# A change to a kernel

A Trainium2 kernel in raw Bass. Each change is traced through the code before it is run; then its result is given, and at the end why.

## The inputs

From the reference program:

~~~python
D_MODEL = 1024
BATCH = 1
SEQ = 512
DEPTH = 1
N_MEM = 256
CONV_CH = D_MODEL
CONV_WIDTH = 31
N_HEADS = 8
HEAD_DIM = D_MODEL // N_HEADS
ATTN_W = N_HEADS * HEAD_DIM
IDX_HEADS = 8
IDX_DIM = 64
TOPK_MAX = 256
Q_BLOCK = 128
X_HEADS = 4
X_HEAD_DIM = 128
X_W = X_HEADS * X_HEAD_DIM
D_FF = 4 * D_MODEL
EPS = 1e-6
IN_SIZES = (CONV_CH, CONV_CH, ATTN_W, ATTN_W, ATTN_W, IDX_HEADS * IDX_DIM, IDX_DIM, IDX_HEADS, D_MODEL, D_MODEL)
IN_WIDTH = sum(IN_SIZES)
ML_HEADS = 4
ML_QK = 64
ML_V = 128
ML_CONV = 4
ML_CHUNK = 64
MLA_HEADS = 8
MLA_NOPE = 64
MLA_ROPE = 32
MLA_V = 64
MLA_Q_RANK = 256
MLA_KV_RANK = 128
ROPE_THETA = 10000.0
D_FF_2 = 4 * D_MODEL
ML_WIDTH = ML_HEADS * ML_V
MLA_WIDTH = MLA_HEADS * MLA_V
MIX_WIDTH = ML_WIDTH + MLA_WIDTH
QK_COLS = 2 * ML_HEADS * ML_QK
GATE_COLS = 2 * ML_HEADS
IN_WIDTH_2 = QK_COLS + 2 * ML_WIDTH + GATE_COLS + MLA_Q_RANK + MLA_KV_RANK + MLA_ROPE
_drawn_inputs = setup_inputs
def setup_inputs(seed=0):
    out = dict(first_inputs(seed))
    for name, value in second_inputs(seed + 1).items():
        if name != "x":
            out[name + "_2"] = value
    return out
def setup_inputs(seed=0):
    import zlib
    import numpy as np
    out = dict(_drawn_inputs(seed))
    spreads = {}
    factors = {'norm_mix_g': 3.359,
     'b_gate': 8.0,
     'conv_ln_g': 5.128,
     'conv_ln_b': 5.342,
     'norm_x_g': 8.0,
     'norm_mem_g': 8.0,
     'conv_b_2': 15.195,
     'q_norm_2': 7.379,
     'kv_norm_2': 2.695,
     'norm_ffn_g': 4.187,
     'ml_head_norm_2': 7.511}
    for name, (base, spread) in spreads.items():
        noise = np.random.default_rng([zlib.crc32(name.encode()), seed]).standard_normal(out[name].shape)
        drawn = base * np.exp(spread * noise) if base else spread * noise
        out[name] = jnp.asarray(drawn.astype(out[name].dtype))
    for name, factor in factors.items():
        out[name] = (out[name] * factor).astype(out[name].dtype)
    return out
~~~

## The kernel

This version passes the check below. Parts that the changes do not touch are left out, as marked.

~~~python
from contextlib import ExitStack
import numpy as np
import concourse.bass as bass
from concourse import mybir
ALU = mybir.AluOpType
ACT = mybir.ActivationFunctionType
AX = mybir.AxisListType
F32 = mybir.dt.float32
F32R = mybir.dt.float32r
I32 = mybir.dt.int32
P = 128
D = 1024
KB = D // P
T = 512
# ... lines 15 to 22 left out
IDX_DIM = 64
# ... lines 24 to 44 left out
CH = {}
_n = 0
for _name, _count in STAGES:
    CH[_name] = _n
# ... lines 49 to 86 left out
gains_ready gate_step gated gates_done gates_late gates_turned gcols_done hg_hi hg_ready ki_split kr_moved
kv_keys_done kv_odd kv_values_done late_landed ln_added ln_hi ln_inv ln_root ln_scaled ln_silu ln_squared ln_sum
logits_ready mean2 mem_added mem_scaled mem_squared mix_added mix_hi mix_ready ml_conv ml_decay ml_den ml_diag
# ... lines 90 to 100 left out
BESIDE_DONE = {2: 0, 4: 1, 6: 2, 9: 3, 15: 4, 21: 5, 27: 6}
BESIDE_BANK = 7
CONV_AT = {0: 0, 5: 1}
SILU_AT = {4: (0, 2), 10: (1, 3)}
KEYS_AT = {0: (1,), 4: (2, 3), 8: (4, 5), 10: (6, 7)}
GATES_AT = 1
EARLY_GATES = 13
CONV_LATE = 2
CONV_EARLY = KB - CONV_LATE
TAPS_A_UNIT = 2
LN_ADD_AT = {4: 1, 8: 2, 12: 3, 16: 4, 20: 5, 24: 6, 31: 7}
LN_VAR_AFTER = 2
MEM_SCALE_AT = 26
def program(nc, stream, xT, memT, cols_in, consts_in, pos_in, out):
    with ExitStack() as ctx:
        def sem(name):
            return ctx.enter_context(nc.semaphore(name))
        def at(name, shape, offset, dt=F32):
            return nc.alloc_sbuf_tensor_at(name, shape, dt, offset=offset)
        W0, A0, B0, C0 = 2048, 34816, 67584, 101376
        G0, H0, QK0, BIAS0, KX0, TMP0, CON0 = 134144, 166912, 183296, 191488, 199680, 207872, 220160
        w_hi = at("w_hi", [P, RING, 1024], W0, F32R)
        w_raw = at("w_raw", [P, RING, 1024], W0 + 16384)
        w_lo = at("w_lo", [P, RING, 1024], W0 + 16384, F32R)
        a_hi = at("a_hi", [P, KB, T], A0, F32R)
        a_lo = at("a_lo", [P, KB, T], A0 + 16384, F32R)
        b_hi = at("b_hi", [P, KB, T], B0, F32R)
        b_lo = at("b_lo", [P, KB, T], B0 + 17408, F32R)
        c_hi = at("c_hi", [P, KB, T], C0, F32R)
        c_lo = at("c_lo", [P, KB, T], C0 + 16384, F32R)
        conv_in = at("conv_in", [P, KB, PAD + T], B0)
        conv_io = at("conv_io", [P, KB, T], B0 + 17408)
        gate_c = at("gate_c", [P, KB, T], G0)
        gate_a = at("gate_a", [P, KB, T], G0 + 16384)
        res = at("res", [P, KB, T], H0)
        values = at("values", [P, TB, D], H0)
        qT = at("qT", [P, 2, T], QK0)
        kT = at("kT", [P, 2, T], QK0 + 4096)
        rstd = at("rstd", [P, T], QK0)
        ssq = at("ssq", [P, T], QK0 + 2048)
        sq = at("sq", [P, 2, T], QK0 + 4096)
        bias = at("bias", [P, TB, T], BIAS0)
        kxT = at("kxT", [P, XH, M], KX0)
        vx = at("vx", [P, MB, XH * P], KX0 + 4096)
        probs = at("probs", [P, 2, T], TMP0 + 4096)
        probsT = at("probsT", [P, 2, T], TMP0 + 8192)
        cols = at("cols", [P, NCOLS], CON0)
        consts = at("consts", [P, NCONST], CON0 + 1792)
        small0 = CON0 + 1792 + NCONST * 4
        top8 = at("top8", [P, 3, 8], small0)
        wiT = at("wiT", [P, TB, IDX_HEADS], small0 + 96)
        rowmax = at("rowmax", [P, 2], small0 + 224)
        negmax = at("negmax", [P, 2], small0 + 256)
        rowsum = at("rowsum", [P, 2], small0 + 288)
        rowinv = at("rowinv", [P, 4], small0 + 320)
        g2g = at("g2g", [P, KB], small0 + 352)
        rtcol = at("rtcol", [P, TB], small0 + 448)
        gcols = at("gcols", [P, 2, TB, ML_HEADS], small0 + 2528)
        fcols = at("fcols", [P, TB, ML_HEADS], small0 + 2656)
        mcol = at("mcol", [P, 4, TB], small0 + 2720)
        ncol = at("ncol", [P, TB], small0 + 2784)
        spread = at("spread", [P, TB, P], TMP0 + 8192)
        x_raw = at("x_raw", [P, KB, T], G0)
        xu_hi = at("xu_hi", [P, KB, T], C0, F32R)
        xu_lo = at("xu_lo", [P, KB, T], C0 + 16384, F32R)
        mem_raw = at("mem_raw", [P, KB, M], G0 + 16384)
        mem_sq = at("mem_sq", [P, KB, M], G0 + 24576)
        mem_hi = at("mem_hi", [P, KB, M], B0 + 17408, F32R)
        mem_lo = at("mem_lo", [P, KB, M], B0 + 25600, F32R)
        mem_rstd = at("mem_rstd", [P, M + MB], TMP0)
# ... lines 171 to 177 stand in the diff
        ln_rstd = at("ln_rstd", [P, T], small0 + 480)
        ln_sq = at("ln_sq", [P, KB, T], B0)
        qxT = at("qxT", [P, XH, T], G0)
        xo_hi = at("xo_hi", [P, XH, T], C0, F32R)
        xo_lo = at("xo_lo", [P, XH, T], C0 + 16384, F32R)
        ff_t = at("ff_t", [P, 2, T], TMP0)
        ff_f = at("ff_f", [P, 2, T], TMP0 + 4096)
        ssq_g = at("ssq_g", [P, T], TMP0 + 8192)
        sq_g = at("sq_g", [P, T], TMP0 + 10240)
        cq_sq = at("cq_sq", [P, 3, T], TMP0)
        cq_rstd = at("cq_rstd", [P, 2, T], TMP0 + 6144)
        cq = at("cq", [P, 3, T], C0)
        cn_hi = at("cn_hi", [P, 3, T], TMP0, F32R)
        cn_lo = at("cn_lo", [P, 3, T], C0 + 24576, F32R)
        ogate = at("ogate", [P, ML_HEADS, T], C0 + 16384)
        qk_in = at("qk_in", [P, 4, ML_TAPS - 1 + T], G0)
        qk_ml = at("qk_ml", [P, 4, T], G0 + 8256)
        q_ml = [at(f"q_ml{h}", [P, T], o) for h, o in enumerate((G0, G0 + 4128, G0 + 2080, G0 + 6208))]
        v_ml = at("v_ml", [P, TB, ML_HEADS, ML_V + 1], G0 + 16448)
        v_mla = [at(f"v_mla{i}", [P, TB // 2, MLA_HEADS * MLA_V], o) for i, o in enumerate((B0 + 22528, G0 + 24704))]
        qh = at("qh", [P, MLA_HEADS, T], BIAS0)
        kh = at("kh", [P, MLA_HEADS, T], C0)
        gt = at("gt", [P, 6, T], B0)
        ropet = at("ropet", [P, 2, T], G0 + 24704)
        angle = at("angle", [P, 2, T], G0)
        rot = at("rot", [P, 2, T], B0 + 22528)
        krT = at("krT", [P, T], B0 + 26624)
        posi = at("posi", [P, T], G0 + 4096, I32)
        qrot = at("qrot", [P, 2, T], B0 + 28672)
        sT = at("sT", [P, 2, T], TMP0)
        decay = at("decay", [P, 2, T], B0 + 12288)
        negm_diag = at("negm_diag", [P, TB, P], B0 + 16384)
        mrow = at("mrow", [P, T], B0 + 18432)
        ml_square = at("ml_square", [P, T], B0 + 20480)
        ml_rows = at("ml_rows", [P, TB, P], C0 + 24576)
        hml = at("hml", [P, 2, T], QK0 + 4096)
        mix_hi = [a_hi[:, k, :] for k in range(KB)]
        mix_lo = [a_lo[:, k, :] for k in range(KB)]
        for k, hi, lo in ((4, B0 + 28672, B0 + 30720), (0, B0 + 2048, B0 + 4096), (5, C0 + 26624, C0 + 28672),
                          (6, C0 + 30720, B0 + 10240), (1, G0 + 28800, B0 + 26624)):
            mix_hi[k] = at(f"mix_hi{k}", [P, T], hi, F32R)[:, :]
            mix_lo[k] = at(f"mix_lo{k}", [P, T], lo, F32R)[:, :]
        o_rows = [at(f"o_rows{p}", [P, TB, P], o) for p, o in enumerate((C0 + 26624, C0, C0 + 4096, C0 + 8192))]
        mixed = at("mixed", [P, KB, T], C0)
        ffy = at("ffy", [P, KB, T], C0 + 16384)
        y_out = at("y_out", [P, KB, T], G0)
        m_rows = nc.dram_tensor("m_rows", [ML_HEADS, T], F32, kind="Internal").ap()
        def col(name, i=0, n=1, p0=0, p1=P):
            return cols[p0:p1, COL[name] + i:COL[name] + i + n]
        def con(name, n, i=0, p0=0, p1=P):
            return consts[p0:p1, CON[name] + i:CON[name] + i + n]
        ident = con("ident", P)
        ones = con("ones", P)
        eps = con("misc", 1, EPS_COL)
        ps = [ctx.enter_context(nc.psum_tensor(f"bank{i}", [P, 512], F32)) for i in range(8)]
        STAT = 4
        raw_landed = [sem(f"raw_landed{i}") for i in range(RING)]
        w_hi_done = sem("w_hi_done")
        w_lo_done = sem("w_lo_done")
        chunk_done = sem("chunk_done")
        evac_act = sem("evac_act")
        evac_dve = sem("evac_dve")
        cols_landed = sem("cols_landed")
        consts_landed = sem("consts_landed")
        mem_landed = sem("mem_landed")
        x_landed = [sem(f"x_landed{i}") for i in range(RING)]
        x_again = sem("x_landed_again")
        out_landed = sem("out_landed")
        sems = {n: sem(n) for n in SEMAPHORES.split()}
        block = ctx.enter_context(nc.Block())
# ... lines 248 to 276 left out
        def _(sp):
            for j, pieces in enumerate(((0, 1), (2,), (3,), ())):
# ... lines 279 to 283 left out
            with sp.Fori(1, CHUNKS // RING) as i:
                for j in range(RING):
                    sp.wait_ge(chunk_done, RING * i + j - (RING - 1))
# ... lines 287 to 297 left out
        def _(pool):
            nc.gpsimd.memset(conv_in[:, :, 0:PAD], 0.0).then_inc(sems["pad_zeroed"], 1)
            def remainder(c, j):
                pool.wait_ge(w_hi_done, c + 1)
                nc.gpsimd.tensor_tensor(w_lo[:, j, :], w_raw[:, j, :], w_hi[:, j, :].bitcast(F32),
                                        ALU.subtract).then_inc(w_lo_done, 1)
            last = CH["FF2"] // RING
            mix = CH["WO"] // RING
            spare = slice(NOPE + ROPE, P)
# ... lines 307 to 333 left out
            def ml_lo(h):
# ... lines 335 to 337 left out
                nc.gpsimd.tensor_tensor(mix_lo[h], hml[:, h % 2, :], mix_hi[h].bitcast(F32), ALU.subtract
# ... lines 339 to 371 left out
        def _(pe):
            def mm(o, l, r, start=True, stop=True):
                return nc.tensor.matmul(o, l, r, start=start, stop=stop)
            def three(o, wh, wl, xh, xl, start, stop):
                mm(o, wh, xh, start, False)
                mm(o, wh, xl, False, False)
                return mm(o, wl, xh, False, stop)
# ... lines 379 to 383 left out
            def chunk(c, slot, o, bank, hi, lo, width=T, ready=None, base=0, first=None, ks=range(KB)):
# ... lines 385 to 388 left out
                for k in ks:
                    if ready is not None:
                        pe.wait_ge(ready, base + k + 1)
                    m = three(ps[bank][:, 0:width], w_slot(w_hi, slot, k), w_slot(w_lo, slot, k),
                              hi[:, k, 0:width], lo[:, k, 0:width], k == 0, k == KB - 1)
                if ks[-1] == KB - 1:
                    m.then_inc(chunk_done, 1)
# ... lines 396 to 406 left out
            def token_major(c0, o0, blocks, hi, lo, ready=None, base=0, beside=None):
                for t in range(RING):
# ... lines 409 to 412 left out
                    for b in range(blocks):
                        if t == 0:
                            bank_free(o0 + b)
                        for kk in range(2):
# ... lines 417 to 422 left out
                            mm(o, xh, wh, k == 0, False)
                            mm(o, xh, wl, False, False)
                            m = mm(o, xl, wh, False, k == KB - 1)
                        if t == RING - 1 and b < blocks - 1:
                            m.then_inc(sems["rows_done"], 1)
                    m.then_inc(chunk_done, 1)
            def stat(n, bank, parts, width=T):
                for k, (s, v, part) in enumerate(parts):
                    if s is not None:
                        pe.wait_ge(s, v)
                    m = mm(ps[bank][:, 0:width], ones, part, k == 0, k == len(parts) - 1)
                m.then_inc(sems["stat_ready"], 1)
            def token_scales(squares, src, n, part=None, last=None):
                if part in (None, 0):
# ... lines 437 to 439 left out
                    for tb in range(TB):
                        b = slice(tb * P, (tb + 1) * P)
                        m = mm(ps[STAT][:, tb:tb + 1], src[:, b], ones[:, 0:1], True, last is None)
                        if last is not None:
                            m = mm(ps[STAT][:, tb:tb + 1], last[1][:, b], ones[:, 0:1], False, True)
                    m.then_inc(sems["stat_ready"], 1)
                if part in (None, 1):
                    pe.wait_ge(sems["spread_done"], n)
                    for tb in range(TB):
                        m = mm(ps[5][:, tb * P:(tb + 1) * P], ones, spread[:, tb, :])
                    m.then_inc(sems["scales_ready"], 1)
            def attend(G0, n_heads, score, value, hook=None):
# ... lines 452 to 457 left out
                def turn(n):
# ... lines 459 to 462 left out
                    for kb in range(keys_of(G, qb) // P):
                        r = slice(kb * P, (kb + 1) * P)
                        m = nc.tensor.transpose(turned_bank(U)[:, r], probs[:, U % 2, r], ident)
                    m.then_inc(sems["pT_ready"], 1)
                def values_out(n):
                    U, G, qb = 4 * G0 + n, G0 + n // 4, n % 4
                    pe.wait_ge(sems["pT_copied"], U + 1)
                    if qb == 0 and G > 0:
                        pe.wait_ge(sems["o_ready"], G)
                    nk = keys_of(G, qb) // P
                    for kb in range(nk):
                        m = mm(out_of(G)[0][:, qb * P:(qb + 1) * P], value(G, kb),
                               probsT[:, U % 2, kb * P:(kb + 1) * P], kb == 0, kb == nk - 1)
                    m.then_inc(sems["pv_done"], 1)
                scores(0)
                scores(1)
                for n in range(n_units):
                    if n + 2 < n_units:
                        scores(n + 2)
                    if hook is not None:
                        hook(n)
                    turn(n)
                    if n >= 1:
                        values_out(n - 1)
                values_out(n_units - 1)
            def x_scales(part, when):
                def beside(t):
                    if t == when:
                        if part == 0:
                            pe.wait_ge(consts_landed, 16)
                        token_scales((sems["squares_added"], KB - 1), x_sq[:, 0, :], 1, part)
                return beside
            token_major(CH["V"], O["V"], TB, xu_hi, xu_lo, sems["start_ready"], 0, x_scales(0, 3))
            token_major(CH["V"] + 4, O["V"] + 4, TB, xu_hi, xu_lo, beside=x_scales(1, 0))
            stage("QI", 4, a_hi, a_lo, T, sems["start_ready"], KB)
            pe.wait_ge(sems["qi_split"], 2)
            stage("KI", 1, a_hi, a_lo)
            pe.wait_ge(sems["mem_added"], 3)
            mm(ps[4][:, 0:M], ones, mem_sq[:, 0, :])
            for b in range(MB):
                m = mm(ps[4][:, M + b:M + b + 1], mem_sq[:, 0, b * P:(b + 1) * P], ones[:, 0:1])
            m.then_inc(sems["stat_ready"], 1)
            pe.wait_ge(evac_act, O["KI"] + 1)
            pe.wait_ge(sems["stat_root"], 1)
            for tb in range(TB):
                m = nc.tensor.transpose(ps[5][:, tb * IDX_HEADS:(tb + 1) * IDX_HEADS],
                                        wi_rows[0:IDX_HEADS, tb * P:(tb + 1) * P],
                                        ident[0:IDX_HEADS, 0:IDX_HEADS])
            m.then_inc(sems["wi_turned"], 1)
            def mem_keys(j, part):
                c, o = CH["MK"] + j, O["MK"] + j
                ks = (range(0, 3), range(3, 6), range(6, 8))[part]
                chunk(c, c % RING, o, o % RING, mem_hi, mem_lo, M, sems["start_ready"] if j == 0 else None, 2 * KB,
                      ks=ks)
            def mem_values(t, b):
                c, o = CH["MV"] + t, O["MV"] + b
                if b == 0:
                    pe.wait_ge(w_lo_done, c + 1)
                if t == 0:
                    bank_free(o)
                for kk in range(2):
                    k = 2 * t + kk
                    xh, xl = mem_hi[:, k, b * P:(b + 1) * P], mem_lo[:, k, b * P:(b + 1) * P]
                    wh, wl = w_slot(w_hi, c % RING, kk, T), w_slot(w_lo, c % RING, kk, T)
                    mm(ps[o % RING][:, :], xh, wh, k == 0, False)
                    mm(ps[o % RING][:, :], xh, wl, False, False)
                    m = mm(ps[o % RING][:, :], xl, wh, False, k == KB - 1)
                if t == RING - 1 and b < MB - 1:
                    m.then_inc(sems["rows_done"], 1)
                elif b == MB - 1:
# ... lines 533 to 547 stand in the diff
                    mem_values(n // 3 - 4, n % 3)
            stage("C", 16, a_hi, a_lo)
            stage("G", EARLY_GATES // RING * RING, a_hi, a_lo)
            for j in range(EARLY_GATES // RING * RING, EARLY_GATES):
                chunk(CH["G"] + j, (CH["G"] + j) % RING, O["G"] + j, (O["G"] + j) % RING, a_hi, a_lo)
            def qk_chunk(n, ks=range(KB)):
                c, o = CH["ATT"] + n, O["ATT"] + n
                if ks[0] == 0:
                    pe.wait_ge(evac_act, o - 1 if n >= 2 else O["ATT"])
                chunk(c, c % RING, None, n % 2, a_hi, a_lo, ks=ks)
            def dsa_score(G, qb, o):
                pe.wait_ge(evac_act, O["ATT"] + 2 * G + 2)
                return mm(o, qT[:, G % 2, qb * P:(qb + 1) * P], kT[:, G % 2, 0:(qb + 1) * P])
            def dsa_hook(n):
                filler, ks = (n - 2) // 2, range(4 * (n % 2), 4 * (n % 2) + 4)
                if filler >= 0:
                    qk_chunk(4 + filler, ks)
            for n in range(4):
                qk_chunk(n)
            pe.wait_ge(sems["conv_done"], CONV_EARLY)
            attend(DSA_G, HEADS, dsa_score,
                   lambda G, kb: values[:, kb, G * P:(G + 1) * P], dsa_hook)
            def ln_total(n):
                pe.wait_ge(sems["ln_added"], (KB - 1) * n)
                mm(ps[STAT][:, :], ones, ln_rstd[:, :]).then_inc(sems["ln_sum"], 1)
            pe.wait_ge(evac_act, DVE_FROM)
            ln_total(1)
            for j in range(KB):
                c, o = CH["AO"] + j, O["AO"] + j
                chunk(c, c % RING, o, o % RING, c_hi, c_lo, ready=sems["o_ready"] if j == 0 else None)
                if j == LN_VAR_AFTER:
                    ln_total(2)
            stage("CO", KB, b_hi, b_lo, ready=sems["convact_ready"])
            stage("MX", KB, a_hi, a_lo, ready=sems["mix_ready"])
            def xq_chunk(h, ks=range(KB)):
                if ks[0] == 0:
                    last = O["QX"] + (h - RING if h < XH - 1 else 0)
                    pe.wait_ge(evac_dve, last + 1 - DVE_FROM)
                chunk(CH["QX"] + h, (CH["QX"] + h) % RING, None, (3, 0, 1, 3)[h], b_hi, b_lo,
                      ready=sems["hg_ready"] if h == 0 else None, ks=ks)
            def x_hook(n):
                if n in X_FILLED:
                    quarter = 2 * 4 + X_FILLED.index(n)
                    xq_chunk(quarter // 4, range(2 * (quarter % 4), 2 * (quarter % 4) + 2))
            xq_chunk(0)
            stat(2, STAT, [(sems["ssq_added"], KB, ssq[:, :])])
            xq_chunk(1)
            def x_score(G, qb, o):
                h = G - X_G
                pe.wait_ge(evac_dve, O["QX"] + h + 1 - DVE_FROM)
                if h == 0 and qb < 2:
                    pe.wait_ge(sems["stat_root"], 3)
                return mm(o, qxT[:, h, qb * P:(qb + 1) * P], kxT[:, h, :])
            attend(X_G, XH, x_score, lambda G, kb: vx[:, kb, (G - X_G) * P:(G - X_G + 1) * P], x_hook)
            for j in range(XH):
                c = CH["OX"] + j
                pe.wait_ge(w_lo_done, c + 1)
                for r in range(2):
                    o = O["OX"] + 2 * j + r
                    bank_free(o)
                    for k in range(XH):
                        if j == 0 and r == 0:
                            pe.wait_ge(sems["o_ready"], X_G + k + 1)
                        m = three(ps[o % RING][:, :], w_slot(w_hi, c % RING, r * XH + k),
                                  w_slot(w_lo, c % RING, r * XH + k), xo_hi[:, k, :], xo_lo[:, k, :],
                                  k == 0, k == XH - 1)
                    if r == 0:
                        m.then_inc(sems["ox_first"], 1)
                m.then_inc(chunk_done, 1)
            def feed_forward(name, s, hset, norm):
# ... lines 618 to 649 left out
            for t in range(2):
# ... lines 651 to 663 left out
                m.then_inc(chunk_done, 1)
# ... lines 665 to 673 left out
            for j in range(TB):
# ... lines 675 to 679 left out
                m.then_inc(chunk_done if j == TB - 1 else sems["kv_values_done"], 1)
            chunk(CH["OA"], CH["OA"] % RING, O["OA"], O["OA"] % RING, a_hi, a_lo)
            def turn_gates():
                pe.wait_ge(evac_dve, O["VM"] - DVE_FROM)
                pe.wait_ge(sems["gates_done"], 1)
                for tb in range(TB):
                    for i, row in enumerate((0, 3)):
# ... lines 687 to 690 left out
            def values_step(tb, k):
# ... lines 692 to 696 left out
                bank = ps[BESIDE_BANK][:, :]
                xh, xl = a_hi[:, k, tb * P:(tb + 1) * P], a_lo[:, k, tb * P:(tb + 1) * P]
                wh, wl = w_slot(w_hi, c % RING, k % 2, T), w_slot(w_lo, c % RING, k % 2, T)
                mm(bank, xh, wh, k == 0, False)
                mm(bank, xh, wl, False, False)
                m = mm(bank, xl, wh, False, k == KB - 1)
                if tb == TB - 1 and k % 2 == 1:
                    m.then_inc(chunk_done, 1)
# ... lines 705 to 720 left out
            def ml_step(h, st):
                if 3 <= st < 3 + TB:
# ... lines 723 to 729 left out
                    mm(shared[:, 0:T - jb * P], qk_ml[:, 2 + h // 2, jb * P:(jb + 1) * P],
                       q_ml[h][:, jb * P:T]).then_inc(sems["ml_s"], 1)
                if 4 <= st < 4 + TB:
# ... lines 733 to 741 left out
                    for qb in range(jb, TB):
                        m = mm(ml_block(qb, ML_V + 1), part[:, (qb - jb) * P:(qb - jb + 1) * P], v_ml[:, jb, h, :],
# ... lines 744 to 756 left out
            def mla_score(G, qb, o):
# ... lines 758 to 761 left out
                return mm(o, qh[:, h, qb * P:(qb + 1) * P], kh[:, h, 0:(qb + 1) * P])
# ... lines 763 to 767 left out
            def latent_turn(n):
                pe.wait_ge(sems["p_ready"], U0 + n + 1)
                pe.wait_ge(sems["pT_copied"], U0 + n)
                for kb in range(n % 4 + 1):
                    r = slice(kb * P, (kb + 1) * P)
                    m = nc.tensor.transpose(ps[6][:, r], probs[:, n % 2, r], ident)
                m.then_inc(sems["pT_ready"], 1)
            def latent_values(n):
# ... lines 776 to 781 left out
                for kb in range(nk):
                    m = mm(ps[2][:, 0:MLA_V], probsT[:, n % 2, kb * P:(kb + 1) * P],
# ... lines 784 to 804 left out
            def wo_step(j, i):
# ... lines 806 to 820 left out
                if i == KB - 1:
                    m.then_inc(chunk_done, 1)
# ... lines 823 to 831 left out
            def norm_pre_mlp(k):
                pe.wait_ge(sems["res_sq"], 4 * KB + k + 1)
                mm(ps[STAT][:, :], ones, sq[:, k % 2, :], k == 0, k == KB - 1).then_inc(sems["post_summed"], 1)
# ... lines 835 to 838 left out
        def _(act):
            A = nc.scalar
            rounded = [0]
            def round_chunk(c, slot, turn):
                act.wait_ge(raw_landed[slot], 16 * turn)
                if not isinstance(c, int) or c >= RING:
                    act.wait_ge(chunk_done, c - (RING - 1))
# ... lines 846 to 851 left out
            def root(n, dst, bank, scale, width=T, sums=None):
# ... lines 853 to 856 left out
                A.activation(dst, ps[bank][:, 0:width], ACT.Sqrt, bias=eps, scale=scale).then_inc(sems["stat_root"], 1)
            def empty(c, o, dst, rows=slice(0, P), width=T, row_block=None):
                if row_block is None:
                    act.wait_ge(chunk_done, c + 1)
# ... lines 861 to 863 left out
            def attend(G0, n_heads, hook=None, after=None):
                n_units = 4 * n_heads
                def exps(n):
# ... lines 867 to 870 left out
                    r = slice(0, keys_of(G, qb))
                    A.activation(probs[:, U % 2, r], ps[4 + U % 2][:, r], ACT.Exp, bias=negmax[:, U % 2:U % 2 + 1],
                                 scale=-1.0, accum_out=rowsum[:, U % 2:U % 2 + 1]).then_inc(sems["p_ready"], 1)
                def turned(n):
# ... lines 875 to 878 left out
                    r = slice(0, keys_of(G, qb))
# ... lines 880 to 913 left out
            def values_out(half):
                for b in range(TB):
                    if b < TB - 1:
                        act.wait_ge(sems["rows_done"], half * (TB - 1) + b + 1)
                    else:
                        act.wait_ge(chunk_done, CH["V"] + 4 * half + 4)
# ... lines 920 to 938 left out
            low, high = slice(0, IDX_DIM), slice(IDX_DIM, 2 * IDX_DIM)
            for j in range(4):
                round_to(CH["QI"] + j)
                act.wait_ge(chunk_done, CH["QI"] + j + 1)
                bank = ps[(O["QI"] + j) % RING]
                A.copy(qi_parts[low, 2 * j, :], bank[low, :])
                A.copy(qi_parts[high, 2 * j + 1, :], bank[high, :]).then_inc(evac_act, 1)
            round_to(CH["KI"])
            act.wait_ge(chunk_done, CH["KI"] + 1)
            bank = ps[O["KI"] % RING]
            A.copy(ki_hi[low, :], bank[low, :])
            A.copy(ki_hi[high, :], bank[low, :])
            A.mul(wi_rows[0:IDX_HEADS, :], bank[IDX_DIM:IDX_DIM + IDX_HEADS, :],
                  float(IDX_HEADS) ** -0.5).then_inc(evac_act, 1)
            for n in range(3 * IDX_HEADS):
                qb = 1 + n // IDX_HEADS
                act.wait_ge(sems["logits_ready"], n + 1)
                if n >= 2:
                    act.wait_ge(sems["score_added"], n - 1)
                A.activation(relu[:, n % 2, 0:(qb + 1) * P], ps[6 + n % 2][:, 0:(qb + 1) * P], ACT.Relu,
                             scale=float(IDX_DIM) ** -0.5).then_inc(sems["relu_ready"], 1)
# ... lines 960 to 968 left out
            for j in range(16):
                c, o = CH["C"] + j, O["C"] + j
                round_to(c)
                act.wait_ge(chunk_done, c + 1)
# ... lines 973 to 976 left out
            for j in range(EARLY_GATES):
                c, o = CH["G"] + j, O["G"] + j
                round_to(c)
                act.wait_ge(chunk_done, c + 1)
                gate = (gate_c if j < KB else gate_a)[:, j % KB, :]
                A.activation(gate, ps[o % RING][:, :], ACT.Sigmoid, bias=col("b_gate", j)).then_inc(evac_act, 1)
            def empty_qk(n):
                c = CH["ATT"] + n
                round_to(c)
                act.wait_ge(chunk_done, c + 1)
# ... lines 987 to 1093 left out
            rr = slice(NOPE, NOPE + ROPE)
# ... lines 1095 to 1113 left out
            g4 = slice(0, ML_HEADS)
# ... lines 1115 to 1138 left out
            for t in range(2):
# ... lines 1140 to 1143 left out
                act.wait_ge(chunk_done, c + 1)
# ... lines 1145 to 1157 left out
            def ml_step(h, st):
# ... lines 1159 to 1186 left out
                if st == 11:
                    act.wait_ge(sems["ml_gated"], h + 1)
                    if h == 2:
                        act.wait_ge(chunk_done, CH["WO"])
                    A.copy(mix_hi[h], hml[:, h % 2, :]).then_inc(sems["ml_hi"], 1)
            cast_at = {9: CH["VM"] + 2, 10: CH["VM"] + 3, 11: CH["OM"], 16: CH["OM"] + 1, 22: CH["OM"] + 2, 28: CH["WO"]}
            def ml_hook(n):
# ... lines 1194 to 1203 left out
                for i, j in enumerate(SILU_AT.get(n, ())):
# ... lines 1205 to 1209 left out
                    for e in range(2):
                        r = slice(ML_QK * e, ML_QK * e + ML_QK)
# ... lines 1212 to 1215 left out
            def latent_exps(n):
# ... lines 1217 to 1219 left out
                r = slice(0, (n % 4 + 1) * P)
                A.activation(probs[:, n % 2, r], ps[4 + n % 2][:, r], ACT.Exp, bias=negmax[:, n % 2:n % 2 + 1],
                             scale=-1.0, accum_out=rowsum[:, n % 2:n % 2 + 1]).then_inc(sems["p_ready"], 1)
            def latent_turned(n):
                act.wait_ge(sems["pT_ready"], U0 + n + 1)
                act.wait_ge(sems["pv_done"], U0 + n - 1)
                r = slice(0, (n % 4 + 1) * P)
                A.copy(probsT[:, n % 2, r], ps[6][:, r]).then_inc(sems["pT_copied"], 1)
            def pair_hi(p):
                act.wait_ge(sems["o_turned"], p + 1)
                if p == MLA_HEADS // 2 - 1:
                    act.wait_ge(chunk_done, CH["WO"])
# ... lines 1232 to 1244 left out
            for j in range(KB):
# ... lines 1246 to 1248 left out
                else:
                    act.wait_ge(chunk_done, CH["WO"] + j + 1)
# ... lines 1251 to 1261 left out
        def _(dve):
# ... lines 1263 to 1277 left out
            def out_lo(G):
                o, hi, lo = out_of(G)
                dve.wait_ge(sems["o_hi"], G + 1)
                V.tensor_tensor(lo, o, hi.bitcast(F32), ALU.subtract).then_inc(sems["o_ready"], 1)
            def attend(G0, n_heads, hook=None):
                n_units = 4 * n_heads
                def mask(n):
                    U, G, qb = 4 * G0 + n, G0 + n // 4, n % 4
                    b = U % 2
                    dve.wait_ge(sems["s_ready"], U + 1)
                    if U >= 2:
                        dve.wait_ge(sems["p_ready"], U - 1)
                    r = slice(0, keys_of(G, qb))
                    o = ps[4 + b][:, r]
                    V.tensor_tensor_reduce(o, o, bias_of(G, qb), -scale_of(G), -TAKEN,
                                           ALU.add, ALU.min, negmax[:, b:b + 1]).then_inc(sems["s_masked"], 1)
                def normalise(n):
                    U, G, qb = 4 * G0 + n, G0 + n // 4, n % 4
                    b = U % 2
                    dve.wait_ge(sems["p_ready"], U + 1)
                    p = probs[:, b, 0:keys_of(G, qb)]
                    V.reciprocal(rowinv[:, b:b + 1], rowsum[:, b:b + 1]).then_inc(sems["p_inv"], 1)
                    dve.wait_ge(sems["p_inv"], U + 1)
                    V.tensor_scalar(p, p, rowinv[:, b:b + 1], None, ALU.mult).then_inc(sems["p_scaled"], 1)
                mask(0)
                mask(1)
                for n in range(n_units):
                    normalise(n)
                    if n + 2 < n_units:
                        mask(n + 2)
                    if hook is not None:
                        hook(n)
                    if n % 4 == 0 and n >= 4:
                        out_lo(G0 + n // 4 - 1)
                out_lo(G0 + n_heads - 1)
            def split_x(k):
                dve.wait_ge(sems["start_hi"], KB + k + 1)
                V.tensor_tensor(a_lo[:, k, :], x_raw[:, k, :], a_hi[:, k, :].bitcast(F32), ALU.subtract
                                ).then_inc(sems["start_ready"], 1)
            def add_start(k):
                dve.wait_ge(sems["squares"], k + 1)
                if k >= 2:
                    dve.wait_ge(sems["squares_added"], k - 1)
                V.tensor_tensor(x_sq[:, 0, :], x_sq[:, 0, :], x_sq[:, k, :], ALU.add).then_inc(sems["squares_added"], 1)
            dve.wait_ge(cols_landed, 16)
            V.tensor_tensor(g2g[:, :], col("norm_final_g", 0, KB), col("norm_pre_mix_2", 0, KB), ALU.mult
                            ).then_inc(sems["gains_ready"], 1)
            for k in range(KB):
                dve.wait_ge(sems["start_hi"], k + 1)
                V.scalar_tensor_tensor(out=xu_lo[:, k, :], in0=x_raw[:, k, :], scalar=col("norm_mix_g", k),
                                       in1=xu_hi[:, k, :].bitcast(F32), op0=ALU.mult, op1=ALU.subtract
                                       ).then_inc(sems["start_ready"], 1)
                if k >= 3 and k % 2 == 1:
                    for i in range(max(k - 3, 1), k - 1):
                        add_start(i)
            for i in range(KB - 2, KB):
                add_start(i)
            dve.wait_ge(consts_landed, 16)
            token_scales(0, 1)
            for k in range(KB):
                V.scalar_tensor_tensor(out=x_raw[:, k, :], in0=x_raw[:, k, :], scalar=col("norm_mix_g", k),
                                       in1=ps[5][:, :], op0=ALU.mult, op1=ALU.mult).then_inc(sems["start_scaled"], 1)
                if k >= 1:
                    split_x(k - 1)
            split_x(KB - 1)
            for k in range(KB):
                dve.wait_ge(sems["start_hi"], 2 * KB + k + 1)
                V.scalar_tensor_tensor(out=mem_lo[:, k, :], in0=mem_raw[:, k, :], scalar=col("norm_mem_g", k),
                                       in1=mem_hi[:, k, :].bitcast(F32), op0=ALU.mult, op1=ALU.subtract
                                       ).then_inc(sems["start_ready"], 1)
            low, high = slice(0, IDX_DIM), slice(IDX_DIM, 2 * IDX_DIM)
            def split_indexer(j):
                dve.wait_ge(evac_act, O["QI"] + j + 1)
                bank = ps_of(O["QI"] + j)
                for n, (own, other) in enumerate(((low, high), (high, low))):
                    if j < 4:
                        V.tensor_tensor(qi_parts[other, 2 * j + n, :], bank[own, :],
# ... lines 1355 to 1363 stand in the diff
                V.tensor_tensor(mem_sq[:, 0:half, :], mem_sq[:, 0:half, :], mem_sq[:, half:2 * half, :], ALU.add
                                ).then_inc(sems["mem_added"], 1)
                dve.wait_ge(sems["mem_added"], n + 1)
            for j in range(1, 5):
                split_indexer(j)
            dve.wait_ge(sems["wi_turned"], 1)
            V.tensor_copy(wiT[:, :, :], ps[5][:, 0:TB * IDX_HEADS].rearrange("p (t h) -> p t h", t=TB)
                          ).then_inc(sems["wi_copied"], 1)
            dve.wait_ge(sems["wi_copied"], 1)
            for n in range(3 * IDX_HEADS):
                qb, h = 1 + n // IDX_HEADS, n % IDX_HEADS
                s, r, w = score[:, qb, 0:(qb + 1) * P], relu[:, n % 2, 0:(qb + 1) * P], wiT[:, qb, h:h + 1]
                dve.wait_ge(sems["relu_ready"], n + 1)
                if h == 0:
                    V.tensor_scalar(s, r, w, None, ALU.mult).then_inc(sems["score_added"], 1)
                else:
                    dve.wait_ge(sems["score_added"], n)
                    V.scalar_tensor_tensor(out=s, in0=r, scalar=w, in1=s, op0=ALU.mult, op1=ALU.add
                                           ).then_inc(sems["score_added"], 1)
            for qb in range(1, TB):
                dve.wait_ge(sems["score_added"], 3 * IDX_HEADS)
                s = score[:, qb, qb * P:(qb + 1) * P]
                V.tensor_tensor(s, s, con("bias", P, T - P), ALU.add).then_inc(sems["score_masked"], 1)
            steps = 0
            dve.wait_ge(sems["score_masked"], TB - 1)
            for _ in range(TOPK // 8):
                for b in range(1, TB):
                    if steps >= 3:
                        dve.wait_ge(sems["topk_step"], steps - 2)
                    V.max(top8[:, b - 1, :], score[:, b, 0:(b + 1) * P]).then_inc(sems["topk_step"], 1)
                    steps += 1
                for b in range(1, TB):
                    dve.wait_ge(sems["topk_step"], steps - 2)
                    s = score[:, b, 0:(b + 1) * P]
                    V.match_replace(s, top8[:, b - 1, :], s, TAKEN).then_inc(sems["topk_step"], 1)
                    steps += 1
            dve.wait_ge(sems["topk_step"], steps)
            for b in range(1, TB):
                s = score[:, b, 0:(b + 1) * P]
                V.tensor_scalar(s, s, TAKEN_BELOW, MASKED, ALU.is_gt, ALU.mult).then_inc(sems["topk_done"], 1)
            dve.wait_ge(sems["pad_zeroed"], 1)
            dve.wait_ge(sems["stat_root"], 2)
            with dve.Fori(0, CONV_EARLY // 2) as r:
                def blk(t, e, a, b):
                    return t[:, bass.ds(2 * r + e, 1), a:b].rearrange("p o n -> p (o n)")
                for e in range(2):
                    dve.wait_ge(evac_act, 4 * r + (O["C"] + 2 * e + 2))
                    u = blk(conv_in, e, PAD, PAD + T)
                    V.tensor_tensor(u, u, blk(conv_io, e, 0, T), ALU.mult).then_inc(sems["gated"], 1)
                for k in range(TAPS):
                    for e in range(2):
                        acc = ps[4 + e][:, :]
                        u = blk(conv_in, e, k, k + T)
                        w = cols[:, bass.ds((2 * r + e) * TAPS + (COL["conv_w"] + k), 1)]
                        if k == 0:
                            dve.wait_ge(sems["gated"], 2 * r + (e + 1))
                            V.tensor_scalar(acc, u, w, cols[:, bass.ds(2 * r + (COL["conv_b"] + e), 1)],
                                            ALU.mult, ALU.add).then_inc(sems["tap_done"], 1)
                            continue
                        dve.wait_ge(sems["tap_done"], 2 * (TAPS - 1) * r + (2 * (k - 1) + e + 1))
                        last = k == TAPS - 1
                        V.scalar_tensor_tensor(out=blk(conv_io, e, 0, T) if last else acc, in0=u, scalar=w,
                                               in1=acc, op0=ALU.mult, op1=ALU.add
                                               ).then_inc(sems["conv_done"] if last else sems["tap_done"], 1)
            for j in range(CONV_EARLY, KB):
                dve.wait_ge(evac_act, O["C"] + 2 * j + 2)
                u = conv_in[:, j, PAD:]
                V.tensor_tensor(u, u, conv_io[:, j, :], ALU.mult).then_inc(sems["gated"], 1)
            def late_tap(i):
                j, k = CONV_EARLY + i // TAPS, i % TAPS
# ... lines 1434 to 1466 left out
            def gate_attn(j):
                dve.wait_ge(chunk_done, CH["AO"] + j + 1)
# ... lines 1469 to 1487 left out
            def split_conv(k):
                dve.wait_ge(sems["ln_hi"], k + 1)
                V.tensor_tensor(b_lo[:, k, :], conv_io[:, k, :], b_hi[:, k, :].bitcast(F32), ALU.subtract
# ... lines 1491 to 1501 left out
            for j in range(KB):
                dve.wait_ge(chunk_done, CH["CO"] + j + 1)
# ... lines 1504 to 1508 left out
                V.tensor_tensor(a_lo[:, j, :], gate_c[:, j, :], a_hi[:, j, :].bitcast(F32), ALU.subtract
# ... lines 1510 to 1520 left out
            def split_residual(hset, i, gain, hi, lo):
                dve.wait_ge(sems["hg_hi"], KB * (min(hset, 3)) + i + 1)
                V.scalar_tensor_tensor(out=lo[:, i, :], in0=res[:, i, :], scalar=gain,
                                       in1=hi[:, i, :].bitcast(F32), op0=ALU.mult, op1=ALU.subtract
                                       ).then_inc(sems["hg_ready"], 1)
            def accumulate(o, t, i, own=True):
                if own:
# ... lines 1528 to 1530 left out
            for j in range(KB):
                dve.wait_ge(chunk_done, CH["MX"] + j + 1)
# ... lines 1533 to 1536 left out
            def x_queries(h):
                dve.wait_ge(chunk_done, CH["QX"] + h + 1)
# ... lines 1539 to 1544 left out
            for j in range(KB):
                if j % 2 == 0:
                    dve.wait_ge(sems["ox_first"], j // 2 + 1)
                else:
                    dve.wait_ge(chunk_done, CH["OX"] + j // 2 + 1)
# ... lines 1550 to 1553 left out
            def ff_group(name, s, g, dst, last=None, beside=None):
                c0, o0 = CH[name], O[name]
                for j in range(2 * KB):
                    if beside is not None:
                        beside(j)
                    dve.wait_ge(chunk_done, g * 16 + (c0 + j + 1))
                    o = g * 16 + (o0 + j)
                    bank = ps[(o0 + j) % RING][:, :]
                    if j < KB:
# ... lines 1563 to 1566 left out
                        V.scalar_tensor_tensor(out=ff_t[:, j % 2, :], in0=bank, scalar=0.0, in1=rstd[:, :],
                                               op0=ALU.max, op1=ALU.mult).then_inc(evac_dve, 1)
                        dve.wait_ge(sems["f_hi"], f + 1)
                        V.tensor_tensor(b_lo[:, j, :], ff_f[:, j % 2, :], b_hi[:, j, :].bitcast(F32), ALU.subtract
                                        ).then_inc(sems["f_ready"], 1)
                    else:
                        i = j - KB
                        if s == 1 and isinstance(g, int) and g == 0:
                            V.tensor_copy(dst[:, i, :], bank).then_inc(evac_dve, 1)
                        else:
                            dve.wait_ge(evac_dve, g * 16 + (o0 + j - DVE_FROM))
                            V.tensor_tensor(dst[:, i, :], bank, dst[:, i, :], ALU.add).then_inc(evac_dve, 1)
# ... lines 1579 to 1594 left out
            rr = slice(NOPE, NOPE + ROPE)
# ... lines 1596 to 1600 left out
            def rotary(j):
# ... lines 1602 to 1605 left out
                if KB < j < KB + 3:
# ... lines 1607 to 1609 left out
                    stepwise(V.tensor_scalar(kq, kq, ROUND, ROUND, ALU.add, ALU.subtract), n + 2)
                    src = ang
                    for i, part in enumerate((PI_HI, PI_MID, PI_LO)):
# ... lines 1613 to 1633 left out
            for i in range(2):
                dve.wait_ge(chunk_done, CH["CQ"] + i + 1)
                V.tensor_tensor(cq[:, i, :], ps_of(O["CQ"] + i), rt[:, :], ALU.mult).then_inc(evac_dve, 1)
            dve.wait_ge(chunk_done, CH["CKV"] + 1)
            V.tensor_tensor(cq[:, 2, :], ps_of(O["CKV"]), rt[:, :], ALU.mult).then_inc(evac_dve, 1)
            dve.wait_ge(chunk_done, CH["KR"] + 1)
# ... lines 1640 to 1644 left out
            def qk_out(j):
                dve.wait_ge(chunk_done, CH["QK"] + j + 1)
                V.tensor_tensor(qk_in[:, j, ML_TAPS - 1:], ps_of(O["QK"] + j), rt[:, :], ALU.mult
                                ).then_inc(evac_dve, 1)
            def qk_tap(pair, k):
                for e, j in enumerate((pair, pair + 2)):
# ... lines 1651 to 1669 left out
            g4 = slice(0, ML_HEADS)
# ... lines 1671 to 1677 left out
            for i in range(3):
                dve.wait_ge(sems["cn_hi_done"], i + 1)
                V.tensor_tensor(cn_lo[:, i, :], cq[:, i, :], cn_hi[:, i, :].bitcast(F32), ALU.subtract
# ... lines 1681 to 1690 left out
            chained(V.tensor_tensor(gt[g4, 1, :], gt[g4, 1, :], gt[g4, 2, :], ALU.subtract))
            chained(V.tensor_tensor_scan(gt[g4, 3, :], gt[g4, 1, :], gt[g4, 5, :], 0.0, ALU.add, ALU.add))
            for t in range(2):
                o = O["UQ"] + 4 * t
                for i, table in enumerate((cosT, sinT)):
# ... lines 1696 to 1708 left out
            for j in range(TB):
                if j < TB - 1:
                    dve.wait_ge(sems["kv_values_done"], j + 1)
                else:
                    dve.wait_ge(chunk_done, CH["UKV"] + 1)
                V.tensor_copy(v_mla[j // 2][:, j % 2, :], ps_of(O["UKV"] + 4 + j)).then_inc(evac_dve, 1)
            chained(V.tensor_tensor(gt[g4, 0, :], gt[g4, 0, :], gt[g4, 3, :], ALU.subtract))
            chained(V.tensor_tensor_scan(gt[g4, 4, :], gt[g4, 5, :], gt[g4, 0, :], 0.0, ALU.add, ALU.max))
            V.tensor_tensor(gt[g4, 3, :], gt[g4, 3, :], gt[g4, 4, :], ALU.add).then_inc(sems["gates_done"], 1)
            def gate_out(j, bank):
                V.tensor_tensor(ogate[:, j, :], bank, rt[:, :], ALU.mult).then_inc(evac_dve, 1)
            dve.wait_ge(chunk_done, CH["OA"] + 1)
            gate_out(0, ps_of(O["OA"]))
            V.memset(v_ml[:, :, :, ML_V:ML_V + 1], 1.0).then_inc(sems["ml_ones"], 1)
            def beside_out(i):
                bank = ps[BESIDE_BANK][:, :]
                if i < TB:
                    if i < TB - 1:
                        dve.wait_ge(sems["vm_rows"], i + 1)
                    else:
                        dve.wait_ge(chunk_done, CH["VM"] + TB)
                    dve.wait_ge(sems["rt_cols"], 1)
                    V.tensor_scalar(v_ml[:, i, :, 0:ML_V], bank.rearrange("p (h v) -> p h v", h=ML_HEADS),
                                    rtcol[:, i:i + 1], None, ALU.mult).then_inc(evac_dve, 1)
                else:
                    dve.wait_ge(chunk_done, CH["OM"] + i - TB + 1)
                    gate_out(i - TB + 1, bank)
            def ml_step(h, st):
# ... lines 1737 to 1745 left out
                if 3 <= st < 3 + TB:
# ... lines 1747 to 1752 left out
                    w = slice(0, T - jb * P)
# ... lines 1754 to 1756 left out
                if st == 8:
                    dve.wait_ge(sems["ml_sq"], h + 1)
                    dve.wait_ge(sems["floors_done"], 1)
                    for i, sign in enumerate((-1.0, 1.0)):
                        for b in range(2):
                            c = slice(2 * b, 2 * b + 2)
# ... lines 1763 to 1812 left out
            def latent_inverse(n):
                dve.wait_ge(sems["p_ready"], U0 + n + 1)
                b = slice(n % 4, n % 4 + 1)
# ... lines 1816 to 1822 left out
            def pair_lo(p):
                dve.wait_ge(sems["o_hi"], MLA_G + p + 1)
                V.tensor_tensor(mix_lo[ML_HEADS + p], ps[2][:, :], mix_hi[ML_HEADS + p].bitcast(F32), ALU.subtract
# ... lines 1826 to 1841 left out
            for j in range(KB):
                dve.wait_ge(chunk_done, CH["WO"] + j + 1)
# ... lines 1844 to 1877 left out
def _stream(i):
    w1, w2 = i["w_in"][0], i["w_in_2"][0]
    kv, chunks = i["wx_kv"][0], []
    def blocks(w, n, c0=0):
        chunks.extend(_block(w, slice(c0 + P * j, c0 + P * (j + 1))) for j in range(n))
    def rows(w, c0):
        chunks.extend(_block(w[2 * P * t:2 * P * (t + 1)], slice(c0, c0 + T)) for t in range(4))
    ca, cg, q0, k0, v0 = 0, D, 2 * D, 3 * D, 4 * D
    qi0 = 5 * D
    ki0 = qi0 + IDX_HEADS * IDX_DIM
    wi0 = ki0 + IDX_DIM
# ... lines 1889 to 1893 left out
    ki[:, 0:IDX_DIM + IDX_HEADS] = w1[:, ki0:g0]
# ... lines 1895 to 1910 left out
    for j in range(XH):
        chunks.append(np.concatenate([_block(wo, slice(P * (2 * j + r), P * (2 * j + r + 1))) for r in range(2)], 1))
# ... lines 1913 to 1936 left out
    for h in range(0, MLA_HEADS, 4):
# ... lines 1938 to 1941 left out
        chunks.append(np.concatenate([_block(w, slice(0, P)) for w in parts], 1))
# ... lines 1943 to 2000 left out
~~~

## The check

Each version is built for the chip and then run in the instruction-level simulator with its race detector on. The run must end, and the outputs must be finite and agree with the reference within bounds. A version can fail by a data race, a semaphore race, a deadlock, NaN or inf, wrong values, a read of memory that it has not written, or a refusal by the build. The simulator fills memory that was never written with NaN and refuses most reads of bytes that still belong to an earlier tile.

## Change 1, to the kernel above

~~~diff
--- before.py
+++ after.py
@@ -171,7 +171,7 @@
         x_sq = at("x_sq", [P, KB, T], B0 + 17408)
         qi_parts = at("qi_parts", [P, IDX_HEADS, T], C0, F32R)
         ki_hi = at("ki_hi", [P, T], C0 + 16384, F32R)
-        ki_lo = at("ki_lo", [P, T], C0 + 18432, F32R)
+        ki_lo = at("ki_lo", [P, 2, T], C0 + 18432, F32R)
         wi_rows = at("wi_rows", [P, T], C0 + 26624)
         relu = at("relu", [P, 2, T], TMP0)
         score = bias
@@ -533,15 +533,14 @@
                     m.then_inc(chunk_done, 1)
             for n in range(3 * IDX_HEADS):
                 qb, h = 1 + n // IDX_HEADS, n % IDX_HEADS
-                r = slice(IDX_DIM * (h % 2), IDX_DIM * (h % 2) + IDX_DIM)
                 if n >= 2:
                     pe.wait_ge(sems["relu_ready"], n - 1)
                 o, keys, b = ps[6 + n % 2][:, 0:(qb + 1) * P], slice(0, (qb + 1) * P), slice(qb * P, (qb + 1) * P)
                 if n == 0:
                     pe.wait_ge(sems["qi_split"], IDX_HEADS)
-                    pe.wait_ge(sems["ki_split"], 2)
+                    pe.wait_ge(sems["ki_split"], 4)
                 mm(o, qi_parts[:, h, b], ki_hi[:, keys], True, False)
-                mm(o, qi_parts[r, h, b], ki_lo[r, keys], False, True).then_inc(sems["logits_ready"], 1)
+                mm(o, qi_parts[:, h, b], ki_lo[:, h % 2, keys], False, True).then_inc(sems["logits_ready"], 1)
                 if n < 12:
                     mem_keys(n // 3, n % 3)
                 elif n % 3 < MB:
@@ -1355,9 +1354,12 @@
                                         qi_parts[own, 2 * j + n, :].bitcast(F32), ALU.subtract
                                         ).then_inc(sems["qi_split"], 1)
                     else:
-                        V.tensor_tensor(ki_lo[own, :], bank[low, :], ki_hi[low, :].bitcast(F32), ALU.subtract
+                        V.tensor_tensor(ki_lo[own, n, :], bank[low, :], ki_hi[low, :].bitcast(F32), ALU.subtract
                                         ).then_inc(sems["ki_split"], 1)
             split_indexer(0)
+            dve.wait_ge(chunk_done, CH["V"] + 8)
+            for n, other in enumerate((high, low)):
+                V.memset(ki_lo[other, n, :].bitcast(F32), 0.0).then_inc(sems["ki_split"], 1)
             V.tensor_tensor(mem_sq[:, :, :], mem_raw[:, :, :], mem_raw[:, :, :], ALU.mult).then_inc(sems["mem_squared"], 1)
             dve.wait_ge(sems["mem_squared"], 1)
             for n, half in enumerate((4, 2, 1)):
~~~

### Trace

1. The diff, hunk by hunk.
- `ki_lo` becomes `[P, 2, T]` at C0+18432, growing from 2048 to 4096 bytes per partition.
- The PE loop of 24 logits drops `r`, waits `ki_split` at 4 instead of 2, and its second matmul takes all 128 partitions of `qi_parts[:, h, b]` and `ki_lo[:, h % 2, keys]`, into banks 6 and 7.
- `split_indexer(4)` writes `ki_lo[own, n, :]`.
- DVE adds a wait on `chunk_done` at `CH["V"] + 8` and two memsets of `ki_lo[other, n, :].bitcast(F32)`, each incrementing `ki_split`.

2. Does the larger `ki_lo` cover a live neighbour? It spans C0+18432 to C0+22528. `qi_parts` is 8·2048 bytes and ends at C0+16384; `ki_hi` spans C0+16384 to C0+18432; `wi_rows` starts at C0+26624. The new 2048 bytes, C0+20480 to C0+22528, meet none of the indexer tensors. `mem_hi`, `mem_lo` and `conv_in` lie under B0.

3. The same bytes belonged to `xu_lo[:, 1, :]` and `xu_lo[:, 2, :]`. Could a memset overwrite them while PE still reads? The readers are the two `token_major` calls, chunks V to V+7, each ending in `m.then_inc(chunk_done, 1)`. The eighth lifts the count to `CH["V"] + 8`, and the added wait asks for exactly that. The Trainium skill states that matmuls complete in program order and that an engine-attached increment fires on completion, so all earlier `xu_lo` reads are over. DVE's own `xu_lo` writes were consumed by PE through `start_ready` before those matmuls, which orders the overwrite too.

4. Can the added wait hang? `split_indexer(0)` has just waited `evac_act` at `O["QI"] + 1`, which ACT raises after `chunk_done` reached `CH["QI"] + 1`. PE issues QI after both V calls. The V chunks need nothing that DVE does after this point, so the wait is already met.

5. Are all four quarters written? In `split_indexer(4)`, n=0 has `own` = low and writes partitions 0–63 of slot 0; n=1 writes partitions 64–127 of slot 1. The memsets take `(high, low)`: n=0 zeroes 64–127 of slot 0, n=1 zeroes 0–63 of slot 1. The four quarters are disjoint and complete, so no unwritten NaN is read.

6. Could `ki_split` at 4 pass early? Increments are two memsets plus two subtractions, four in all; the value 4 needs every one. The memsets come first in DVE order and the subtractions later, after `evac_act` reports KI. A remaining wait at 2 would now mean something else, but the only printed wait is the changed one; other uses, if any, are in left-out lines.

7. Values. Even head h=0: `qi_parts` holds the high part in the low half and the remainder in the high half. Old second product: q_hi·k_lo over 64 rows. New: q_hi·k_lo plus q_lo·0. Odd head h=1: slot 1 has zero low and k_lo high, matching the high part in the high half. Middle trip n=12 (qb=2, h=4) uses slot 0, 384 keys; last n=23 (qb=3, h=7) uses slot 1, 512 keys, one 2 KiB bank. `qi_split` at 8 ensures finite remainders, so zero times them adds nothing.

8. Are the matmul shapes and banks sound? Contraction is 128 with a 128-column stationary operand; start and stop flags are unchanged, and the `relu_ready` wait still frees each bank. Both matmuls now use the same full row extent.

9. Is the memset operand legal? VectorE may write SBUF; starts at partitions 64 and 0 lie on quadrant borders, and a memset has no two-input quadrant hazard. The view is a same-width F32 view of F32R bytes, and zero has the same value in either format. Whether a builder requires every writer of an F32R matmul operand to carry that type, the Trainium skill does not say; no printed line settles it, so a residual risk stays.

10. Later reuse: `c_lo` covers these bytes. DVE's `out_lo` follows its waits on `relu_ready` up to 24, and each relu follows `logits_ready` of that matmul, so all `ki_lo` reads precede it.

11. Weighing: the riskiest new access is the memset over former `xu_lo` bytes, closed by `dve.wait_ge(chunk_done, CH["V"] + 8)`. Coverage, count and arithmetic agree. The forecast is a pass, with a build refusal of the F32 memset as the main remaining doubt.

Verdict before the run: it passes the check (chance of passing: 80 in 100).

### Result

The version passed the check.

## Why change 1 passed

A near version read memory that it had not written, or went out of bounds:

~~~text
RuntimeError: Attempt to read data for sbuf tensor ki_lo_100 (id: 57) accessed memory that's potentially conflicting with
  - ki_pad_101 (line 119, 
~~~

From that version to this one:

~~~diff
--- before.py
+++ after.py
@@ -173,5 +173,4 @@
         ki_hi = at("ki_hi", [P, T], C0 + 16384, F32R)
         ki_lo = at("ki_lo", [P, 2, T], C0 + 18432, F32R)
-        ki_pad = at("ki_pad", [P, 2, T], C0 + 18432)
         wi_rows = at("wi_rows", [P, T], C0 + 26624)
         relu = at("relu", [P, 2, T], TMP0)
@@ -1361,5 +1360,5 @@
             dve.wait_ge(chunk_done, CH["V"] + 8)
             for n, other in enumerate((high, low)):
-                V.memset(ki_pad[other, n, :], 0.0).then_inc(sems["ki_split"], 1)
+                V.memset(ki_lo[other, n, :].bitcast(F32), 0.0).then_inc(sems["ki_split"], 1)
             V.tensor_tensor(mem_sq[:, :, :], mem_raw[:, :, :], mem_raw[:, :, :], ALU.mult).then_inc(sems["mem_squared"], 1)
             dve.wait_ge(sems["mem_squared"], 1)
~~~

The place most easily broken is the zeroed half of `ki_lo`. The second matmul now contracts all 128 partitions of `ki_lo[:, h % 2, keys]`, while the subtractions write only partitions 0–63 of slot 0 and 64–127 of slot 1. The other two quarters get their zeros solely from `V.memset(ki_lo[other, n, :].bitcast(F32), 0.0)`, and PE starts only at `ki_split` 4, which needs both memsets and both subtractions. The terms q_lo·0 then add nothing.

The near version zeroed the same bytes through `ki_pad`, a second tensor at C0+18432. Its message names a read of `ki_lo_100` conflicting with `ki_pad_101`: to the simulator those quarters still belonged to `ki_pad`. The deciding rule comes from the check's text and this message: for most reads, this matmul's among them, bytes must be last written under the name through which they are read. `bitcast` changes the type and keeps the tensor, so ownership stays with `ki_lo`.

The bytes earlier held `xu_lo[:, 1, :]` and `xu_lo[:, 2, :]`; `dve.wait_ge(chunk_done, CH["V"] + 8)` orders the memsets after PE's last reads. The old kernel wrote both halves of its `ki_lo` by subtraction and read only `ki_lo[r, keys]`, the half that matches the head, so it needed no padding. On a chip both names address the same bytes; that is not run.

The trace in hindsight. The forecast was right. Step 5 decided it by finding all four quarters written under the name `ki_lo`, with step 6 showing that `ki_split` 4 needs all four increments and step 3 closing the reuse of the `xu_lo` bytes. 

The result settles step 9's doubt: the build accepts an F32 `bitcast` memset of an F32R matmul operand here. It also found no early pass on `ki_split` (step 6). Step 10 rested partly on the left-out `out_of`, and step 4 partly on the left-out body of `stage`. The trace did not ask how the simulator treats a read through one name of bytes last written through another; in this version the padding is written and read through `ki_lo` alone.

To carry over. When a matmul is widened over rows formerly unread, check that every added partition is written before the read, through the same tensor (a `bitcast` view counts), and that the raised semaphore count includes those writes.
